# Transformer stack: sparse attention, SSD, gated convolution, feed-forward layers, adaptive modulation

A Trainium2 kernel in raw Bass, and a series of changes to it. Each change is traced through the code, then its result is given.

The kernel streams weight panels through four `raw` slots that SP fills by DMA; ACT rounds each panel into `whi`, DVE makes the remainder `wlo`, and PE multiplies with three hi/lo matmuls per block. Attention runs as two hardware loops of four trips, each with eight units u that pass through scores, masking, exponentials, transposes and value products, using PSUM banks 0 to 6. Beside those loops Pool sums eight slices of the modulation product into `ada_acc`, PE spreads each slice into `bank[7]`, and DVE copies it into `mod`. The later phases are feed-forward layers, a chunked SSD scan and a gated convolution, with many buffers overlaid in one arena. The engines are ordered against each other by explicit semaphores, and `Chain` counts the instructions that an engine passes to it so that the engine can wait for itself.

## The inputs

The reference program's inputs, by name, type and shape:

~~~text
x: float32 [1, 512, 1024]
norm_gains: float32 [2, 4, 1024]
nsa_w_in: float32 [1, 1024, 2608]
nsa_cmp_pos: float32 [1, 2, 32, 64]
nsa_cmp_w1: float32 [1, 2, 2048, 256]
nsa_cmp_w2: float32 [1, 2, 256, 64]
nsa_w_out: float32 [1, 1024, 1024]
ssd_w_in: float32 [1, 1024, 5152]
ssd_conv_w: float32 [1, 4, 3072]
ssd_conv_b: float32 [1, 3072]
ssd_dt_bias: float32 [1, 32]
ssd_a_log: float32 [1, 32]
ssd_d: float32 [1, 32]
ssd_norm_w: float32 [1, 2048]
ssd_w_out: float32 [1, 2048, 1024]
ffn_w_up: float32 [2, 1024, 5632]
ffn_conv_w: float32 [2, 3, 5632]
ffn_conv_b: float32 [2, 5632]
ffn_w_down: float32 [2, 2816, 1024]
c_2: float32 [1, 1024]
ada_w_2: float32 [1, 1024, 6144]
ada_b_2: float32 [1, 6144]
norm_gains_2: float32 [1, 4, 1024]
conv_w_in_2: float32 [1, 1024, 3072]
conv_w_2: float32 [1, 3, 1024]
conv_w_out_2: float32 [1, 1024, 1024]
attn_w_qkv_2: float32 [0, 1024, 3072]
attn_rel_bias_2: float32 [0, 16, 513]
attn_w_out_2: float32 [0, 1024, 1024]
ffn_w_gate_up_2: float32 [1, 1024, 5632]
ffn_w_down_2: float32 [1, 2816, 1024]
~~~

## The kernel

This version passes the check below. Parts that the changes do not touch are left out, as marked.

~~~python
from contextlib import ExitStack
import numpy as np
import concourse.bass as bass
from concourse import mybir
F32 = mybir.dt.float32
F32R = mybir.dt.float32r
ALU = mybir.AluOpType
ACT = mybir.ActivationFunctionType
AX = mybir.AxisListType
P = 128
S = 512
NT = S // P
D = 1024
KD = D // P
FH = 2816
KF = FH // P
HALF_F = KF // 2
HD = 64
NQ = 8
NC = (S - 32) // 16 + 1
SH = 32
CH = 24
NZ = 16
EPS = 1e-6
NEG = -1e30
QSCALE = HD ** -0.5
ADA_SLICE = 768
ADA_SLICES = 6 * D // ADA_SLICE
PHASES = [
# ... lines 30 to 33 left out
START, COUNT, BLOCKS, PER_TILE, DRAM_AT = {}, {}, {}, {}, {}
PANEL_BLOCKS = []
# ... lines 36 to 45 left out
TOTAL = len(PANEL_BLOCKS)
N8, N11 = _at8, _at11
OPERANDS = [("NSA_IN", 8), ("NSA_OUT", 8), ("UP1", 8), ("DOWN1", KF), ("SSD_IN", 8), ("SSD_OUT", NZ),
            ("UP2", 8), ("DOWN2", KF), ("CONV_IN", 8), ("CONV_OUT", 8), ("UP3", 8), ("DOWN3", KF)]
XT = {}
# ... lines 51 to 54 left out
EV, MV = {}, {}
# ... lines 56 to 65 left out
PARAMS = [("gains", 64), ("gains2", 32), ("ssd_w", CH * 4), ("ssd_b", CH), ("ffn_w", 2 * 44 * 3), ("ffn_b", 2 * 44),
          ("dskip", NZ), ("norm_w", NZ), ("c", KD), ("ada_b", 48), ("pos", 32), ("w2", 256), ("cw", 8 * 3)]
COL = {}
# ... lines 69 to 72 left out
NPAR = _n
class Chain:
    def __init__(self, eng, sem):
        self.eng, self.sem, self.n, self.off = eng, sem, 0, 0
    def __call__(self, ins):
        ins.then_inc(self.sem, 1)
        self.n += 1
        return self.n + self.off
    def wait(self, value=None):
        self.eng.wait_ge(self.sem, self.n + self.off if value is None else value)
def static(i):
    return isinstance(i, int)
def walk(eng, n, step, chain=None, per=0):
# ... lines 86 to 117 left out
def build(nc, w8, w11, xT, params, heads, w_cmp, w_ada, out, stop=None):
    with ExitStack() as ctx:
        def sem(name):
            return ctx.enter_context(nc.semaphore(name))
# ... lines 122 to 134 left out
        RAWW = HALF_F * P
# ... lines 136 to 144 left out
        par = sb("par", [P, NPAR])
        hpar = sb("hpar", [SH, 4])
        small = sb("small", [P, 32])
        csil = sb("csil", [P, KD])
# ... lines 149 to 153 left out
        def at(kb):
            return arena + int(kb * 1024)
# ... lines 156 to 160 left out
        UP = 516
# ... lines 162 to 181 left out
        mcmp = sb("mcmp", [P, NT, NC], F32, at(113))
        stat = sb("stat", [P, 2, 32], F32, at(113.75))
        ada_acc = sb("ada_acc", [P, ADA_SLICE], F32, at(114))
        ada_w = sb("ada_w", [P, 2, ADA_SLICE], F32, at(117))
# ... lines 186 to 189 left out
        ylo = sb("ylo", [P, NZ, S], F32R, at(16))
        xdt = sb("xdt", [P, SH, HD], F32, at(0))
        xdec = sb("xdec", [P, SH, HD], F32, at(8))
        state = sb("state", [P, SH, HD], F32, at(16))
        btok = sb("btok", [P, 4, P], F32, at(24))
        ebuf = sb("ebuf", [P, 2, S], F32, at(26))
        usum = sb("usum", [P, P], F32, at(30))
        smask = sb("smask", [P, P], F32, at(30.5))
        cbuf = sb("cbuf", [P, P], F32, at(31))
        xbuf = sb("xbuf", [P, 2, S], F32, at(112))
        spad = sb("spad", [P, UP], F32, at(116))
        cacc = sb("cacc", [P, 2, S], F32, at(118.25))
        dtt = sb("dtt", [SH, 2, S], F32, at(122.25))
        dtk = sb("dtk", [P, NT, 2, SH], F32, at(126.25))
        acs = sb("acs", [P, 3, SH], F32, at(127.25))
        dw = sb("dw", [SH, 5, S], F32, at(0))
        cc = sb("cc", [P, KD, S], F32, at(32))
        cy = sb("cy", [P, KD, S], F32, at(48))
        yc_hi = sb("yc_hi", [P, KD, S], F32R, at(64))
        yc_lo = sb("yc_lo", [P, KD, S], F32R, at(80))
        m_conv = sb("m_conv", [P, KD, S], F32, at(96))
        cpad = sb("cpad", [P, UP], F32, at(112))
        cyt = sb("cyt", [P, 2, S], F32, at(115))
        bank = [ctx.enter_context(nc.psum_tensor(f"bank{k}", [P, 512], F32)) for k in range(8)]
        stat_ps, bc_ps = bank[5], bank[4]
        s_raw = [sem(f"raw_landed{k}") for k in range(4)]
        s_in = sem("inputs_landed")
        s_const = sem("constants_made")
        s_carry = [sem(f"waits_taken_{e}") for e in ("sp", "dve", "pool")]
        s_hi = sem("weight_hi_made")
        s_lo = sem("weight_lo_made")
        s_pe = sem("panels_multiplied")
        s_ev = sem("in_tiles_taken")
        s_m = sem("out_tiles_taken")
        s_xh = sem("operand_hi_made")
        s_xt = sem("operand_lo_made")
        s_h = sem("residual_updated")
        s_sa = sem("squares_made")
# ... lines 228 to 251 left out
        s_S = sem("scores_made")
        s_sc = sem("scores_masked")
        s_nb = sem("negative_max_made")
        s_e = sem("exps_made")
        s_P = sem("probs_scaled")
        s_T = sem("probs_turned")
        s_tv = sem("turned_kept_dve")
        s_ta = sem("turned_kept_act")
        s_pv = sem("pv_made")
        s_ada_w = [sem(f"ada_w_landed{k}") for k in range(2)]
        s_ada = sem("ada_slices_summed")
        s_adap = sem("ada_slices_spread")
        s_csil = sem("c_silu")
        s_cacc = sem("conv_sums_made")
        s_cv = sem("conv_silu_made")
        s_dt = sem("dt_steps")
        s_dta = sem("dt_act_steps")
        s_dtp = sem("dt_turned")
        s_dtk = sem("dt_kept")
        s_xtp = sem("x_turned")
        s_xd = sem("x_dt_made")
        s_bt = sem("b_kept")
        s_ac = sem("cumsums_made")
        s_acv = sem("cumsums_kept")
        s_dec = sem("decays_made")
        s_xdec = sem("x_decayed")
        s_cb = sem("cb_made")
        s_cbk = sem("cb_kept")
        s_lb = sem("cumsums_spread")
        s_ein = sem("segments_made")
        s_ee = sem("segment_exps")
        s_xe = sem("spread_exps")
        s_w = sem("ssd_weights_made")
        s_cx = sem("c_scaled")
        s_y = sem("y_made")
# ... lines 287 to 290 left out
        def col(name, k=0, rows=P):
            c = COL[name] + k
            return par[0:rows, c:c + 1]
        block = ctx.enter_context(nc.Block())
        def psum_ap(t):
            return bank[t][:, :]
        @block.sync
        def _(sp):
            sp.dma_start(h[:, 0:4, :], xT[:, 0:4, :]).then_inc(s_in, 16)
            sp.dma_start(h[:, 4:8, :], xT[:, 4:8, :]).then_inc(s_in, 16)
            sp.dma_start(par[:, :], params).then_inc(s_in, 16)
            sp.dma_start(hpar[:, 0:2], heads).then_inc(s_in, 16)
            def load(name, c, i):
                g = START[name] + c
                nb = BLOCKS[name]
                if g >= 4 or not static(i):
                    sp.wait_ge(s_raw[g % 4], 16 * (g // 4) + 16 * i)
                    if not static(i):
                        sp.sem_inc(s_carry[0], 1)
                    sp.wait_ge(s_lo, g - 3 + 4 * i)
                    if not static(i):
                        sp.sem_inc(s_carry[0], 1)
                src = (w8 if nb == 8 else w11)[DRAM_AT[name] + c + 4 * i]
                sp.dma_start(raw[g % 4][:, 0:nb * P], src).then_inc(s_raw[g % 4], 16)
            for name, n, _, _ in PHASES:
                walk(sp, n, lambda c, i: load(name, c, i))
            sp.wait_ge(s_out, 16 * 8)
        @block.gpsimd
        def _(pool):
            chain = Chain(pool, s_pool)
            chain(pool.memset(ident[:, :], 0.0))
# ... lines 322 to 349 left out
            def ada_load(k, s):
                pool.dma_start(ada_w[:, k % 2, :], w_ada[s, k]).then_inc(s_ada_w[k % 2], 16)
            pool.wait_ge(s_csil, 1)
            before = chain.n
            per = 2 * KD - 1
            with pool.Fori(0, ADA_SLICES) as s:
                chain.off = s * per
                chain.wait()
                ada_load(0, s)
                ada_load(1, s)
                for k in range(KD):
                    pool.wait_ge(s_ada_w[k % 2], 16 * (k // 2 + 1) + 16 * (KD // 2) * s)
                    pool.sem_inc(s_carry[2], 1)
                    if k == 0:
                        done = chain(pool.tensor_scalar(ada_acc[:, :], ada_w[:, 0, :], csil[:, 0:1], 1.0,
                                                        ALU.mult, ALU.mult))
                    else:
                        chain(pool.tensor_scalar(ada_w[:, k % 2, :], ada_w[:, k % 2, :], csil[:, k:k + 1], 1.0,
                                                 ALU.mult, ALU.mult))
                        chain.wait()
                        ins = pool.tensor_tensor(ada_acc[:, :], ada_acc[:, :], ada_w[:, k % 2, :], ALU.add)
                        if k < KD - 1:
                            done = chain(ins)
                        else:
                            ins.then_inc(s_ada, 1)
                            pool.wait_ge(s_ada, s + 1)
                            pool.sem_inc(s_carry[2], 1)
                            chain(pool.memset(small[:, 31:32], 0.0))
                    if k + 2 < KD:
                        pool.wait_ge(s_pool, done)
                        ada_load(k + 2, s)
                pool.wait_ge(s_adap, s + 1)
            assert chain.n - before == per, (chain.n - before, per)
            chain.n = before + per * ADA_SLICES
            chain.off = 0
            add_squares(KD)
            add_squares(KD)
            pool.wait_ge(s_pe, START["SSD_IN"] + 41)
            chain(pool.memset(usum[:, :], 1.0))
            chain(pool.memset(smask[:, :], 0.0))
            chain.wait()
# ... lines 391 to 396 left out
            for c in range(NT):
                tok = slice(c * P, (c + 1) * P)
                if c < NT - 1:
# ... lines 400 to 403 left out
                    for k in range(4):
                        hs = slice(8 * k, 8 * k + 8)
                        pool.tensor_tensor(xdec[:, hs, :], xdt[:, hs, :],
                                           acs[:, 1, hs].unsqueeze(2).to_broadcast([P, 8, HD]),
                                           ALU.mult).then_inc(s_xdec, 1)
                if c > 0:
# ... lines 410 to 421 left out
        def _(pe):
            def stats_a(q):
                pe.wait_ge(s_sq, q + 1)
                if q:
                    pe.wait_ge(s_ms, q)
                for t in range(NT):
                    mm = pe.matmul(stat_ps[:, t:t + 1], ssum[:, t * P:(t + 1) * P], ones[:, 0:1],
                                   start=True, stop=True)
                mm.then_inc(s_stat, 1)
            def stats_b(q):
                pe.wait_ge(s_diag, q + 1)
                if q:
                    pe.wait_ge(s_rb, q)
                pe.matmul(bc_ps[:, :], ones[:, :], tmp[:, 0, :], start=True, stop=True).then_inc(s_bc, 1)
            def gemm(name, hi, lo, taken, taken_at, q=None, panels=None, others=()):
                st, nb, per = START[name], BLOCKS[name], PER_TILE[name]
                n = panels or COUNT[name]
                nbank = 4 if per == 1 else 2
                for s_, v in others:
                    pe.wait_ge(s_, v)
                def weights(c, i):
                    pe.wait_ge(s_lo, st + c + 1 + 4 * i)
                def bank_free(c, i):
                    t = c // per
                    if not static(i) or t >= nbank:
                        pe.wait_ge(taken, taken_at + t - nbank + 1 + (4 // per) * i)
                def block_of(c, kb, bk):
                    w = (st + c) % 2
                    k = kb + nb * (c % per)
                    first, last = k == 0, k == nb * per - 1
                    cols = slice(kb * P, (kb + 1) * P)
                    pe.matmul(bk, whi[w][:, cols], hi[:, k, :], start=first, stop=False)
                    pe.matmul(bk, whi[w][:, cols], lo[:, k, :], start=False, stop=False)
                    return pe.matmul(bk, wlo[w][:, cols], hi[:, k, :], start=False, stop=last)
                def step(c, i):
                    bk = psum_ap((c // per) % nbank)
                    if c in (0, 1) and static(i) and per == 1:
                        if c == 0:
                            weights(1, 0)
                            for kb in range(nb):
                                pe.wait_ge(s_xt, XT[name] + kb + 1)
                                for cc_ in (0, 1):
                                    mm = block_of(cc_, kb, psum_ap(cc_))
# ... lines 465 to 472 left out
                    for kb in range(nb):
                        if static(i) and c < per:
                            pe.wait_ge(s_xt, XT[name] + kb + nb * c + 1)
                        mm = block_of(c, kb, bk)
                    mm.then_inc(s_pe, 1)
                    if static(i) and c == 2 and q is not None:
                        stats_b(q)
                walk(pe, n, step)
# ... lines 481 to 525 left out
            pe.wait_ge(s_v, 1)
            pe.wait_ge(s_gtp, 1)
            for j in range(2):
                with pe.Fori(4 * j, 4 * j + 4) as t:
                    def scores(u):
                        qt, a = u // 2, u % 2
                        rows = slice(a * HD, (a + 1) * HD)
                        n = (qt + 1) * P
                        q_ = qst[rows, qt * P:(qt + 1) * P]
                        if u:
                            pe.wait_ge(s_sc, u + 8 * t)
                        pe.matmul(bank[0][:, 0:n], q_, qkv[rows, 12 + j, 0:n], start=True, stop=True)
                        pe.matmul(bank[1][:, 0:n], q_, qkv[rows, 14 + j, 0:n], start=True, stop=True)
                        pe.matmul(bank[2][:, 0:NC], q_, kct[rows, j, :], start=True, stop=True).then_inc(s_S, 1)
                    def turn(u):
                        qt = u // 2
                        pe.wait_ge(s_P, 1 + u + 8 * t)
                        if u:
                            pe.wait_ge(s_tv, u + 8 * t)
                            pe.wait_ge(s_ta, u + 8 * t)
                        for r in range(2):
                            for kb in range(qt + 1):
                                ks = slice(kb * P, (kb + 1) * P)
                                pe.transpose(bank[3 + r][:, ks], pbuf[:, u % 2, r, ks], ident[:, :])
                        pe.transpose(bank[5][0:NC, 0:P], pcmp[:, u % 2, 0:NC], ident[:, :]).then_inc(s_T, 1)
                    def pv(u):
                        qt, a = u // 2, u % 2
                        o = bank[6][a * HD:(a + 1) * HD, qt * P:(qt + 1) * P]
                        pe.wait_ge(s_tv, 1 + u + 8 * t)
                        pe.wait_ge(s_ta, 1 + u + 8 * t)
                        if u == 0:
                            pe.wait_ge(s_xt, XT["NSA_OUT"] + t)
                        g = 2 * j + a
                        for r in range(2):
                            for kb in range(qt + 1):
                                pe.matmul(o, vtok[:, kb, r * 256 + g * HD:r * 256 + (g + 1) * HD],
                                          pt[:, u % 2, r, kb * P:(kb + 1) * P], start=r == 0 and kb == 0, stop=False,
                                          skip_group_check=True)
                        pe.matmul(o, vct[:, g, :], ptc[:, u % 2, :], start=False, stop=True,
                                  skip_group_check=True).then_inc(s_pv, 1)
                    pe.wait_ge(s_qst, 1 + t)
                    scores(0)
                    for u in range(8):
                        if u < 7:
                            scores(u + 1)
                        turn(u)
                        if u:
                            pv(u - 1)
                    pv(7)
                    pe.wait_ge(s_ada, 1 + t)
                    for f in range(ADA_SLICE // P):
                        mm = pe.matmul(bank[7][:, f:f + 1], ada_acc[:, f * P:(f + 1) * P], ones[:, 0:1],
                                       start=True, stop=True)
                    mm.then_inc(s_adap, 1)
            outs = [(s_ev, EV["UP1"]), (s_sc, 64), (s_tv, 64), (s_ta, 64)]
            gemm("NSA_OUT", xhi, xlo, s_m, MV["NSA_OUT"], others=outs)
            stats_a(Q_NSA_POST)
            stats_b(Q_NSA_POST)
            gemm("UP1", xhi, xlo, s_ev, EV["UP1"], Q_F1_PRE, others=[(s_m, 8)])
            gemm("DOWN1", hid_hi, hid_lo, s_m, MV["DOWN1"], others=[(s_ev, EV["SSD_IN"])])
# ... lines 586 to 590 left out
            for t in range(NT):
                for r in range(2):
                    mm = pe.transpose(bank[5][:, (2 * t + r) * SH:(2 * t + r + 1) * SH],
                                      dtt[:, r, t * P:(t + 1) * P], ident[0:SH, 0:SH])
            mm.then_inc(s_dtp, 1)
            pe.wait_ge(s_const, 2)
            pe.wait_ge(s_cv, 40)
            pe.wait_ge(s_ev, EV["UP2"])
            for c in range(NT):
# ... lines 600 to 616 left out
                dta = dtk[:, c, 1, :]
                pe.matmul(bank[5][:, 0:SH], usum[:, :], dta, start=True, stop=True)
                pe.matmul(bank[5][:, SH:2 * SH], ones[:, :], dta, start=True, stop=True).then_inc(s_ac, 1)
                pe.wait_ge(s_xd, 4 * (c + 1))
                for g in range(4):
                    G = 4 * c + g
# ... lines 623 to 626 left out
                    for v in range(2):
                        U = 2 * G + v
# ... lines 629 to 641 left out
                    for v in range(2):
                        U = 2 * G + v
# ... lines 644 to 688 left out
        def _(act):
            chain = Chain(act, s_act)
            def weight_hi(g, i):
                if g >= TOTAL:
                    return
                n = PANEL_BLOCKS[g] * P
                act.wait_ge(s_raw[g % 4], 16 * (g // 4 + 1) + 16 * i)
                if g >= 2:
                    act.wait_ge(s_pe, g - 1 + 4 * i)
                act.activation(whi[g % 2][:, 0:n], raw[g % 4][:, 0:n], ACT.Copy).then_inc(s_hi, 1)
            def stats_root(q):
                act.wait_ge(s_ms, q + 1)
                act.activation(root, ms, ACT.Sqrt).then_inc(s_sqrt, 1)
            def stats_keep(q):
                act.wait_ge(s_bc, q + 1)
                act.activation(rstd_b[:, :], bc_ps[:, :], ACT.Copy).then_inc(s_rb, 1)
            added = [0]
            def square(src, j, n):
                need = added[0] + (max(1, j - 2) if j >= 2 else 0)
                if need:
                    act.wait_ge(s_pa, need)
                act.activation(sqr[:, j % 2, :], src, ACT.Square).then_inc(s_sa, 1)
                if j == n - 1:
                    added[0] += n - 1
# ... lines 713 to 726 left out
                def step(c, i):
                    weight_hi(st + c + 2, i)
                    if c % per == per - 1:
                        t = c // per
                        act.wait_ge(s_pe, st + c + 1 + 4 * i)
                        act.activation(m[:, t + (4 // per) * i, :], psum_ap(t % (4 if per == 1 else 2)), ACT.Copy)\
                            .then_inc(s_m, 1)
                walk(act, COUNT[name], step)
            def operands(name, gain, updated):
                for j in range(KD):
                    if updated is not None:
                        act.wait_ge(s_h, updated + j + 1)
                    act.activation(xhi[:, j, :], h[:, j, :], ACT.Copy, scale=gain(j)).then_inc(s_xh, 1)
                    square(h[:, j, :], j, KD)
            def ffn_post(gates_before, hidden_before):
                def post(c, i):
                    t = c // 2 + 2 * i
                    if c % 2 == 0:
                        act.wait_ge(s_cg, gates_before + t + 1)
                        act.activation(sg[:, :], tmp[:, 0, :], ACT.Silu).then_inc(s_sg, 1)
                    else:
                        act.wait_ge(s_hid, hidden_before + t + 1)
                        act.activation(hid_hi[:, c // 2 + 2 * i, :], hid[:, :], ACT.Copy).then_inc(s_xh, 1)
                return post
# ... lines 751 to 779 left out
            for j in range(2):
                with act.Fori(4 * j, 4 * j + 4) as t:
                    def exps(u):
# ... lines 783 to 790 left out
                        act.activation(pcmp[:, b, 0:NC], pcmp[:, b, 0:NC], ACT.Exp, scale=QSCALE,
                                       bias=stat[:, b, 6:7], accum_out=stat[:, b, 10:11]).then_inc(s_e, 1)
                    def keep(u):
                        n = (u // 2 + 1) * P
                        act.wait_ge(s_T, 1 + u + 8 * t)
                        if u >= 2:
                            act.wait_ge(s_pv, u - 1 + 8 * t)
                        act.activation(ptc[:, u % 2, :], bank[5][0:NC, 0:P], ACT.Copy)
                        act.activation(pt[:, u % 2, 1, 0:n], bank[4][:, 0:n], ACT.Copy).then_inc(s_ta, 1)
                    exps(0)
                    for u in range(8):
# ... lines 802 to 815 left out
            def ssd_post(c, i):
                if c < 40:
                    act.wait_ge(s_cacc, c + 1 + 4 * i)
                    act.activation(ssd_dst(c, i), cacc[:, c % 2, :], ACT.Silu).then_inc(s_cv, 1)
            st = START["SSD_IN"]
            zone = {"z": False}
            def ssd_dst(c, i):
                return zb[:, c - 24 + 4 * i, :] if zone["z"] else cv[:, c + 4 * i, :]
            def ssd_step(c, i):
                weight_hi(st + c + 2, i)
                if static(i) and c == 0:
                    stats_root(Q_SSD_PRE)
                    return
                if static(i) and c == 1:
                    stats_keep(Q_SSD_PRE)
                    ssd_post(0, 0)
                ssd_post(c, i)
# ... lines 833 to 840 left out
            for c in range(NT):
# ... lines 842 to 848 left out
                if c:
                    act.wait_ge(s_stk, 4 * c)
                act.activation(acs[:, 1:3, :], acs[:, 1:3, :], ACT.Exp).then_inc(s_dec, 1)
                for g in range(4):
                    G = 4 * c + g
# ... lines 854 to 857 left out
                    for v in range(2):
                        U = 2 * G + v
# ... lines 860 to 866 left out
            def group_squares(g):
                act.wait_ge(s_yk, 12 + g + 1)
                for j in range(4):
                    square(zb[:, 4 * g + j, :], j, 4)
# ... lines 871 to 899 left out
            def conv_post(c, i):
                if c >= 16:
                    act.wait_ge(s_hid, 2 * KF + NZ + KD + c - 16 + 1)
                    act.activation(yc_hi[:, c - 16, :], cyt[:, c % 2, :], ACT.Copy).then_inc(s_xh, 1)
# ... lines 904 to 912 left out
            def up3_post(c, i):
                if c % 2 == 0:
                    act.wait_ge(s_pe, START["UP3"] + c + 1 + 4 * i)
                    if not static(i) or c >= 2:
                        act.wait_ge(s_hid, base_t + c // 2 + 2 * i)
                    act.activation(sg[:, :], psum_ap(c % 4), ACT.Silu).then_inc(s_sg, 1)
                else:
                    act.wait_ge(s_hid, base_t + c // 2 + 1 + 2 * i)
                    act.activation(hid_hi[:, c // 2 + 2 * i, :], hid[:, :], ACT.Copy).then_inc(s_xh, 1)
# ... lines 922 to 930 left out
        def _(dve):
            chain = Chain(dve, s_dve)
            def weight_lo(g, i):
                if g >= TOTAL:
                    return
                n = PANEL_BLOCKS[g] * P
                dve.wait_ge(s_hi, g + 1 + 4 * i)
                dve.tensor_tensor(wlo[g % 2][:, 0:n], raw[g % 4][:, 0:n], whi[g % 2][:, 0:n].bitcast(F32),
                                  ALU.subtract).then_inc(s_lo, 1)
            def stats(q, width):
                dve.wait_ge(s_stat, q + 1)
                dve.tensor_scalar(ms, stat_ps[:, 0:4], 1.0 / width, EPS, ALU.mult, ALU.add).then_inc(s_ms, 1)
                dve.wait_ge(s_sqrt, q + 1)
                chain(dve.reciprocal(rt, root))
                chain.wait()
                dve.tensor_tensor(tmp[:, 0, :].rearrange("p (a b) -> p a b", a=NT),
                                  ident[:, :].unsqueeze(1).to_broadcast([P, NT, P]),
                                  rt.unsqueeze(2).to_broadcast([P, NT, P]), ALU.mult).then_inc(s_diag, 1)
            def operand_lo(name, j, gain):
                dve.wait_ge(s_xh, XT[name] + j + 1)
                dve.scalar_tensor_tensor(out=xlo[:, j, :], in0=h[:, j, :], scalar=gain(j),
                                         in1=xhi[:, j, :].bitcast(F32), op0=ALU.mult, op1=ALU.subtract)\
                    .then_inc(s_xt, 1)
            def update(q, m, post_gain, name=None, pre_gain=None):
                dve.wait_ge(s_rb, q + 1)
# ... lines 956 to 986 left out
            def ffn_up(name, layer, xt_at, tile_at, q):
                st, ev = START[name], EV[name]
                def lo_of(c, i):
                    dve.wait_ge(s_xh, xt_at + c // 2 + 1 + 2 * i)
                    dve.tensor_tensor(hid_lo[:, c // 2 + 2 * i, :], hid[:, :],
                                      hid_hi[:, c // 2 + 2 * i, :].bitcast(F32), ALU.subtract).then_inc(s_xt, 1)
                def step(c, i):
                    weight_lo(st + c + 2, i)
# ... lines 995 to 1008 left out
                    def wc(tap):
                        return par[:, bass.ds(COL["ffn_w"] + 3 * k + tap, 1)]
# ... lines 1011 to 1038 left out
            def nsa_take(c, i):
                dve.wait_ge(s_pe, c + 1 + 4 * i)
                if static(i) and c == 16:
                    dve.tensor_tensor(gt[:, :], bank[0][0:48, :], rstd_b[0:48, :], ALU.mult).then_inc(s_ev, 1)
                else:
                    dve.tensor_tensor(qkv[:, c + 4 * i, :], psum_ap(c % 4), rstd_b[:, :], ALU.mult)\
                        .then_inc(s_ev, 1)
            def nsa_step(c, i):
                weight_lo(START["NSA_IN"] + c + 2, i)
                if static(i) and c == 0:
                    stats(Q_NSA_PRE, D)
                    return
                if static(i) and c == 1:
                    dve.wait_ge(s_rb, 1)
                    nsa_take(0, 0)
                if static(i) and c > 16:
                    return
                nsa_take(c, i)
# ... lines 1057 to 1085 left out
            for j in range(2):
                before, per = chain.n, 8 * 3 + 2
                with dve.Fori(4 * j, 4 * j + 4) as t:
                    chain.off = (t - 4 * j) * per
                    def masked(u):
                        qt, b = u // 2, u % 2
                        n = (qt + 1) * P
                        dve.wait_ge(s_S, 1 + u + 8 * t)
                        if u >= 2:
                            dve.wait_ge(s_T, u - 1 + 8 * t)
                        dve.sem_inc(s_carry[1], 1)
                        for r in range(2):
                            dve.tensor_tensor_reduce(pbuf[:, b, r, 0:n], bank[r][:, 0:n], mbig[:, S - n:S], 1.0,
                                                     -3e38, ALU.add, ALU.max, stat[:, b, r:r + 1])
                        dve.tensor_tensor_reduce(pcmp[:, b, 0:NC], bank[2][:, 0:NC], mcmp[:, qt, :], 1.0,
                                                 -3e38, ALU.add, ALU.max, stat[:, b, 2:3]).then_inc(s_sc, 1)
                        dve.wait_ge(s_sc, 1 + u + 8 * t)
                        dve.tensor_scalar(stat[:, b, 4:7], stat[:, b, 0:3], -QSCALE, None, ALU.mult)\
                            .then_inc(s_nb, 1)
                    def scaled(u):
                        qt, b = u // 2, u % 2
                        n = (qt + 1) * P
                        dve.wait_ge(s_e, 3 + 3 * u + 24 * t)
                        chain(dve.reciprocal(stat[:, b, 12:15], stat[:, b, 8:11]))
                        hd = (8 * j + 4 * b) - 4 * j
                        gsel = gtok[:, qt, bass.ds(3 * hd + 3 * t + 1, 2)]
                        gcmp = gtok[:, qt, bass.ds(3 * hd + 3 * t, 1)]
                        chain.wait()
                        dve.tensor_tensor(stat[:, b, 16:18], stat[:, b, 12:14], gsel, ALU.mult)
                        if qt == 0:
                            chain(dve.scalar_tensor_tensor(out=stat[:, b, 18:19], in0=stat[:, b, 14:15],
                                                           scalar=rowok[:, 0:1], in1=gcmp,
                                                           op0=ALU.mult, op1=ALU.mult))
                        else:
                            chain(dve.tensor_tensor(stat[:, b, 18:19], stat[:, b, 14:15], gcmp, ALU.mult))
                        chain.wait()
                        chain(dve.tensor_scalar(pcmp[:, b, 0:NC], pcmp[:, b, 0:NC], stat[:, b, 18:19], None,
                                                ALU.mult))
                        dve.tensor_scalar(pbuf[:, b, 0, 0:n], pbuf[:, b, 0, 0:n], stat[:, b, 16:17], None, ALU.mult)
                        dve.tensor_scalar(pbuf[:, b, 1, 0:n], pbuf[:, b, 1, 0:n], stat[:, b, 17:18], None,
                                          ALU.mult).then_inc(s_P, 1)
                    def keep(u):
                        n = (u // 2 + 1) * P
                        dve.wait_ge(s_T, 1 + u + 8 * t)
                        if u >= 2:
                            dve.wait_ge(s_pv, u - 1 + 8 * t)
                        dve.tensor_copy(pt[:, u % 2, 0, 0:n], bank[3][:, 0:n]).then_inc(s_tv, 1)
                    dve.tensor_copy(qst[:, :], qkv[:, t, :]).then_inc(s_qst, 1)
                    masked(0)
# ... lines 1135 to 1137 left out
                        if u:
                            keep(u - 1)
                        scaled(u)
                    keep(7)
                    dve.wait_ge(s_xh, XT["NSA_OUT"] + 1 + t)
                    chain(dve.tensor_tensor(xlo[:, t, :], bank[6][:, :], xhi[:, t, :].bitcast(F32), ALU.subtract))
                    dve.wait_ge(s_adap, 1 + t)
                    chain(dve.tensor_copy(mod[:, bass.ds(6 * t, 6)], bank[7][:, 0:6]))
                    chain.wait()
                    dve.tensor_copy(stat[:, 0, 31:32], stat[:, 0, 16:17]).then_inc(s_xt, 1)
                assert chain.n - before == per, (chain.n - before, per)
                chain.n, chain.off = before + 4 * per, 0
            chain(dve.tensor_tensor(mod[:, :], mod[:, :], par[:, COL["ada_b"]:COL["ada_b"] + 48], ALU.add))
            chain.wait()
            g2 = par[:, COL["gains2"]:COL["gains2"] + 32].rearrange("p (a k) -> p a k", a=4)
            md = mod[:, :].rearrange("p (a k) -> p a k", a=6)
            for f in range(2):
                chain(dve.tensor_scalar(gmod[:, 2 * f, :], md[:, 3 * f + 1, :], 1.0, None, ALU.add))
                chain.wait()
# ... lines 1157 to 1163 left out
            chain.wait()
            ffn_up("UP1", 0, XT["DOWN1"], 0, Q_F1_PRE)
            project_out("DOWN1", m_x)
            stats(Q_F1_POST, D)
# ... lines 1168 to 1172 left out
            def ssd_take(c, i):
                dve.wait_ge(s_pe, st + c + 1 + 4 * i)
                if c == 40:
                    dve.tensor_tensor(dw[:, 0, :], bank[0][0:SH, :], rstd_b[0:SH, :], ALU.mult).then_inc(s_ev, 1)
                    return
                if not static(i) or c >= 2:
                    dve.wait_ge(s_cv, c - 1 + 4 * i)
                if zone["z"]:
# ... lines 1181 to 1203 left out
            def ssd_step(c, i):
                weight_lo(st + c + 2, i)
                if static(i) and c == 0:
                    stats(Q_SSD_PRE, D)
                    return
                if static(i) and c == 1:
                    dve.wait_ge(s_rb, Q_SSD_PRE + 1)
                    ssd_take(0, 0)
                ssd_take(c, i)
# ... lines 1213 to 1245 left out
            for c in range(NT):
# ... lines 1247 to 1261 left out
                chain.wait()
                dve.tensor_tensor(acs[:, 1, :], acs[:, 2, :], acs[:, 0, :], ALU.subtract).then_inc(s_acv, 1)
                dve.wait_ge(s_dec, c + 1)
                def segments(g, v):
                    U = 8 * c + 2 * g + v
# ... lines 1267 to 1269 left out
                    for k in range(4):
                        hd = 8 * g + 4 * v + k
                        ins = dve.scalar_tensor_tensor(
                            out=ebuf[:, v, k * P:(k + 1) * P], in0=bank[v][:, k * P:(k + 1) * P],
                            scalar=acs[:, 0, hd:hd + 1], in1=smask[:, :], op0=ALU.subtract, op1=ALU.add)
                    ins.then_inc(s_ein, 1)
                def weights(g, v):
                    U = 8 * c + 2 * g + v
                    dve.wait_ge(s_ee, U + 1)
                    dve.wait_ge(s_cbk, 4 * c + g + 1)
                    dve.tensor_tensor(ebuf[:, v, :].rearrange("p (a l) -> p a l", a=4),
                                      ebuf[:, v, :].rearrange("p (a l) -> p a l", a=4),
                                      cbuf[:, :].unsqueeze(1).to_broadcast([P, 4, P]), ALU.mult).then_inc(s_w, 1)
                for g in range(4):
                    G = 4 * c + g
# ... lines 1285 to 1297 left out
                    if c < NT - 1:
# ... lines 1299 to 1303 left out
                        else:
                            chain(dve.tensor_tensor(state[:, hs, :], state[:, hs, :],
                                                    acs[:, 2, hs].unsqueeze(2).to_broadcast([P, 8, HD]), ALU.mult))
                            chain.wait()
                            dve.tensor_tensor(state[:, hs, :], state[:, hs, :], pr, ALU.add).then_inc(s_stk, 1)
            for g in range(4):
# ... lines 1310 to 1314 left out
                for j in range(4 * g, 4 * g + 4):
                    dve.wait_ge(s_xh, XT["SSD_OUT"] + j + 1)
                    dve.tensor_tensor(ylo[:, j, :], zb[:, j, :], yhi[:, j, :].bitcast(F32), ALU.subtract)\
                        .then_inc(s_xt, 1)
            project_out("SSD_OUT", m_x)
            stats(Q_SSD_POST, D)
            update(Q_SSD_POST, m_x, lambda j: col("gains", 40 + j), "UP2", lambda j: col("gains", 48 + j))
            chain(dve.memset(upad[:, :, 0:2], 0.0))
            chain.wait()
            ffn_up("UP2", 1, XT["DOWN2"], KF, Q_F2_PRE)
            project_out("DOWN2", m_x)
            stats(Q_F2_POST, D)
            update(Q_F2_POST, m_x, lambda j: col("gains", 56 + j))
            def modulated(q, f, name):
                stats(q, D)
                dve.wait_ge(s_rb, q + 1)
                def low(j):
                    dve.wait_ge(s_xh, XT[name] + j + 1)
                    dve.scalar_tensor_tensor(out=xlo[:, j, :], in0=tmp[:, j % 2, :],
                                             scalar=mod[:, 24 * f + j:24 * f + j + 1],
                                             in1=xhi[:, j, :].bitcast(F32), op0=ALU.add, op1=ALU.subtract)\
                        .then_inc(s_xt, 1)
                for j in range(KD):
                    if j >= 2:
                        dve.wait_ge(s_xt, XT[name] + j - 1)
                    dve.scalar_tensor_tensor(out=tmp[:, j % 2, :], in0=h[:, j, :], scalar=gmod[:, 2 * f, j:j + 1],
                                             in1=rstd_b[:, :], op0=ALU.mult, op1=ALU.mult).then_inc(s_hid, 1)
                    if j:
                        low(j - 1)
                low(KD - 1)
            modulated(Q_CONV_PRE, 0, "CONV_IN")
            chain(dve.memset(cpad[:, 0:2], 0.0))
            chain.wait()
            st, ev = START["CONV_IN"], EV["CONV_IN"]
            def conv_low(t):
                dve.wait_ge(s_xh, XT["CONV_OUT"] + t + 1)
                dve.tensor_tensor(yc_lo[:, t, :], cyt[:, t % 2, :], yc_hi[:, t, :].bitcast(F32), ALU.subtract)\
                    .then_inc(s_xt, 1)
            for c in range(24):
                weight_lo(st + c + 2, 0)
                dve.wait_ge(s_pe, st + c + 1)
                t = c % 8
                if c < 8:
                    dve.tensor_copy(cc[:, t, :], psum_ap(c % 4)).then_inc(s_ev, 1)
                elif c < 16:
                    dve.wait_ge(s_ev, ev + 8)
                    chain.wait()
                    dve.tensor_tensor(cpad[:, 2:2 + S], psum_ap(c % 4), cc[:, t, :], ALU.mult).then_inc(s_ev, 1)
                    dve.wait_ge(s_ev, ev + c + 1)
                    chain(dve.tensor_scalar(cy[:, t, :], cpad[:, 2:2 + S], col("cw", 3 * t + 2), None, ALU.mult))
                    for tap in (1, 0):
                        chain.wait()
                        chain(dve.scalar_tensor_tensor(out=cy[:, t, :], in0=cpad[:, tap:tap + S],
                                                       scalar=col("cw", 3 * t + tap), in1=cy[:, t, :],
                                                       op0=ALU.mult, op1=ALU.add))
                else:
                    chain.wait()
                    if t >= 2:
                        dve.wait_ge(s_xt, XT["CONV_OUT"] + t - 1)
                    chain(dve.tensor_tensor(cyt[:, t % 2, :], psum_ap(c % 4), cy[:, t, :], ALU.mult))
                    chain.wait()
                    dve.tensor_copy(small[:, 28:29], rt[:, 0:1]).then_inc(s_ev, 1)
                    dve.tensor_copy(small[:, 27:28], rt[:, 0:1]).then_inc(s_hid, 1)
                    if t:
                        conv_low(t - 1)
            conv_low(7)
            project_out("CONV_OUT", m_conv)
            stats(Q_CONV_POST, D)
            update(Q_CONV_POST, m_conv, lambda j: gmod[:, 1, j:j + 1])
            modulated(Q_F3_PRE, 1, "UP3")
            st, ev = START["UP3"], EV["UP3"]
            def low3(c, i):
                t = c // 2 + 2 * i
                dve.wait_ge(s_xh, XT["DOWN3"] + 1 + t)
                dve.tensor_tensor(hid_lo[:, t, :], hid[:, :], hid_hi[:, t, :].bitcast(F32), ALU.subtract)\
                    .then_inc(s_xt, 1)
            def step3(c, i):
                weight_lo(st + c + 2, i)
                if c % 2 == 0:
                    if not static(i) or c:
                        low3(c - 2, i)
                    dve.wait_ge(s_sg, 2 * KF + c // 2 + 1 + 2 * i)
                    dve.tensor_copy(small[:, 28:29], rt[:, 0:1]).then_inc(s_ev, 1)
                else:
                    dve.wait_ge(s_pe, st + c + 1 + 4 * i)
                    dve.wait_ge(s_xt, XT["DOWN3"] + c // 2 + 2 * i)
                    chain(dve.tensor_tensor(hid[:, :], psum_ap(c % 4), sg[:, :], ALU.mult))
                    chain.wait()
                    dve.tensor_copy(small[:, 28:29], rt[:, 0:1]).then_inc(s_ev, 1)
                    dve.tensor_copy(small[:, 27:28], rt[:, 0:1]).then_inc(s_hid, 1)
            walk(dve, 44, step3, chain, 2)
            low3(42, 0)
            project_out("DOWN3", m_x)
            stats(Q_F3_POST, D)
            update(Q_F3_POST, m_x, lambda j: gmod[:, 3, j:j + 1])
def pack(inputs):
    v = {k: np.asarray(a) for k, a in inputs.items()}
    def panels(w):
        k, f = w.shape
        return w.reshape(k // P, P, f // P, P).transpose(2, 1, 0, 3).reshape(f // P, P, k)
    def halves(w):
        k, f = w.shape
        w = w.reshape(2, k // 2 // P, P, f // P, P).transpose(3, 0, 2, 1, 4)
        return w.reshape(2 * f // P, P, k // 2)
    def paired(a, b):
        return np.stack([panels(a), panels(b)], 1).reshape(2 * a.shape[1] // P, P, a.shape[0])
# ... lines 1421 to 1442 left out
    def cols(a):
        return a.reshape(-1, P).T
    def taps(a, tiles):
        return a.reshape(a.shape[0], tiles, P).transpose(2, 1, 0).reshape(P, -1)
    def pair_cols(a):
        return np.stack([a[..., FH:].reshape(-1, KF, P), a[..., :FH].reshape(-1, KF, P)], 2).reshape(-1, 2 * FH)
# ... lines 1449 to 1463 left out
def kernel(**inputs):
# ... lines 1465 to 1468 left out
    for name, a in pack(inputs).items():
        arrays[name] = np.ascontiguousarray(a)
        args.append(nc.dram_tensor(name, arrays[name].shape, F32, kind="ExternalInput").ap())
    out = nc.dram_tensor("out_t", (P, KD, S), F32, kind="ExternalOutput").ap()
# ... lines 1473 to 1476 left out
~~~

## The check

Each version is built for the chip and then run in the instruction-level simulator with its race detector on. The run must end, and the outputs must be finite and agree with the reference within bounds. A version can fail by a data race (a PSUM bank conflict among them), a semaphore race, a deadlock, NaN or inf, wrong values, a read of memory that it has not written, or a refusal by the build. The simulator fills memory that was never written with NaN and refuses most reads of bytes that still belong to an earlier tile.

## Change 1, to the kernel above

This one passes the check and is taken as given; a later change starts from it.

~~~diff
--- before.py
+++ after.py
@@ -305,11 +305,7 @@
                 nb = BLOCKS[name]
                 if g >= 4 or not static(i):
                     sp.wait_ge(s_raw[g % 4], 16 * (g // 4) + 16 * i)
-                    if not static(i):
-                        sp.sem_inc(s_carry[0], 1)
                     sp.wait_ge(s_lo, g - 3 + 4 * i)
-                    if not static(i):
-                        sp.sem_inc(s_carry[0], 1)
                 src = (w8 if nb == 8 else w11)[DRAM_AT[name] + c + 4 * i]
                 sp.dma_start(raw[g % 4][:, 0:nb * P], src).then_inc(s_raw[g % 4], 16)
             for name, n, _, _ in PHASES:
@@ -359,8 +355,8 @@
                 ada_load(1, s)
                 for k in range(KD):
                     pool.wait_ge(s_ada_w[k % 2], 16 * (k // 2 + 1) + 16 * (KD // 2) * s)
-                    pool.sem_inc(s_carry[2], 1)
                     if k == 0:
+                        pool.wait_ge(s_adap, s)
                         done = chain(pool.tensor_scalar(ada_acc[:, :], ada_w[:, 0, :], csil[:, 0:1], 1.0,
                                                         ALU.mult, ALU.mult))
                     else:
@@ -373,7 +369,6 @@
                         else:
                             ins.then_inc(s_ada, 1)
                             pool.wait_ge(s_ada, s + 1)
-                            pool.sem_inc(s_carry[2], 1)
                             chain(pool.memset(small[:, 31:32], 0.0))
                     if k + 2 < KD:
                         pool.wait_ge(s_pool, done)
~~~

## Change 2, to the kernel above

~~~diff
--- before.py
+++ after.py
@@ -540,9 +540,8 @@
                     def turn(u):
                         qt = u // 2
                         pe.wait_ge(s_P, 1 + u + 8 * t)
-                        if u:
-                            pe.wait_ge(s_tv, u + 8 * t)
-                            pe.wait_ge(s_ta, u + 8 * t)
+                        pe.wait_ge(s_tv, u + 8 * t)
+                        pe.wait_ge(s_ta, u + 8 * t)
                         for r in range(2):
                             for kb in range(qt + 1):
                                 ks = slice(kb * P, (kb + 1) * P)
~~~

The change makes the waits on s_tv and s_ta in turn unconditional, so that u == 0 also waits for 8 * t. Two things are to be checked: whether both keep functions can bring s_tv and s_ta to 8 * t before turn(0) of iteration t runs, and whether the transposes into bank[3], bank[4] and bank[5] follow the previous iteration's last reads of them.

In trip t the new waits ask `s_tv` and `s_ta` for 8 * t at u == 0. DVE's `keep(u)` raises `s_tv` once and ACT's `keep(u)` raises `s_ta` once, eight each per trip; the `outs` list asks both for 64 after eight trips. For t = 0 the value is 0 and the wait passes at once. For later trips PE has just run `pv(7)` of trip t - 1, whose waits are 1 + 7 + 8 * (t - 1) = 8 * t on the same two semaphores. The new waits therefore ask only for counts that PE has already seen, and no circle arises.

The transposes of `turn(0)` write `bank[3]`, `bank[4]` and `bank[5]`. The last reads before them are in `keep(7)` of the previous trip: DVE copies `bank[3]` and raises `s_tv`; ACT copies `bank[5]`, then `bank[4]`, in its strict FIFO, and raises `s_ta` on the second copy. Count 8 * t includes both `keep(7)` calls, so all three banks are free. For u of 1 and above the waits are unchanged.

Verdict: it passes the check.

Result: the version passed the check.

## Change 3, on top of change 1

~~~diff
--- before.py
+++ after.py
@@ -215,7 +215,6 @@
         s_raw = [sem(f"raw_landed{k}") for k in range(4)]
         s_in = sem("inputs_landed")
         s_const = sem("constants_made")
-        s_carry = [sem(f"waits_taken_{e}") for e in ("sp", "dve", "pool")]
         s_hi = sem("weight_hi_made")
         s_lo = sem("weight_lo_made")
         s_pe = sem("panels_multiplied")
@@ -261,6 +260,7 @@
         s_ada_w = [sem(f"ada_w_landed{k}") for k in range(2)]
         s_ada = sem("ada_slices_summed")
         s_adap = sem("ada_slices_spread")
+        s_mod = sem("ada_slices_kept")
         s_csil = sem("c_silu")
         s_cacc = sem("conv_sums_made")
         s_cv = sem("conv_silu_made")
@@ -373,7 +373,6 @@
                     if k + 2 < KD:
                         pool.wait_ge(s_pool, done)
                         ada_load(k + 2, s)
-                pool.wait_ge(s_adap, s + 1)
             assert chain.n - before == per, (chain.n - before, per)
             chain.n = before + per * ADA_SLICES
             chain.off = 0
@@ -527,17 +526,15 @@
                         rows = slice(a * HD, (a + 1) * HD)
                         n = (qt + 1) * P
                         q_ = qst[rows, qt * P:(qt + 1) * P]
-                        if u:
-                            pe.wait_ge(s_sc, u + 8 * t)
+                        pe.wait_ge(s_sc, u + 8 * t)
                         pe.matmul(bank[0][:, 0:n], q_, qkv[rows, 12 + j, 0:n], start=True, stop=True)
                         pe.matmul(bank[1][:, 0:n], q_, qkv[rows, 14 + j, 0:n], start=True, stop=True)
                         pe.matmul(bank[2][:, 0:NC], q_, kct[rows, j, :], start=True, stop=True).then_inc(s_S, 1)
                     def turn(u):
                         qt = u // 2
                         pe.wait_ge(s_P, 1 + u + 8 * t)
-                        if u:
-                            pe.wait_ge(s_tv, u + 8 * t)
-                            pe.wait_ge(s_ta, u + 8 * t)
+                        pe.wait_ge(s_tv, u + 8 * t)
+                        pe.wait_ge(s_ta, u + 8 * t)
                         for r in range(2):
                             for kb in range(qt + 1):
                                 ks = slice(kb * P, (kb + 1) * P)
@@ -568,6 +565,7 @@
                             pv(u - 1)
                     pv(7)
                     pe.wait_ge(s_ada, 1 + t)
+                    pe.wait_ge(s_mod, t)
                     for f in range(ADA_SLICE // P):
                         mm = pe.matmul(bank[7][:, f:f + 1], ada_acc[:, f * P:(f + 1) * P], ones[:, 0:1],
                                        start=True, stop=True)
@@ -1088,7 +1086,6 @@
                         dve.wait_ge(s_S, 1 + u + 8 * t)
                         if u >= 2:
                             dve.wait_ge(s_T, u - 1 + 8 * t)
-                        dve.sem_inc(s_carry[1], 1)
                         for r in range(2):
                             dve.tensor_tensor_reduce(pbuf[:, b, r, 0:n], bank[r][:, 0:n], mbig[:, S - n:S], 1.0,
                                                      -3e38, ALU.add, ALU.max, stat[:, b, r:r + 1])
@@ -1139,6 +1136,7 @@
                     dve.wait_ge(s_adap, 1 + t)
                     chain(dve.tensor_copy(mod[:, bass.ds(6 * t, 6)], bank[7][:, 0:6]))
                     chain.wait()
+                    dve.tensor_copy(stat[:, 0, 30:31], stat[:, 0, 16:17]).then_inc(s_mod, 1)
                     dve.tensor_copy(stat[:, 0, 31:32], stat[:, 0, 16:17]).then_inc(s_xt, 1)
                 assert chain.n - before == per, (chain.n - before, per)
                 chain.n, chain.off = before + 4 * per, 0
@@ -1353,7 +1351,6 @@
                     dve.tensor_copy(cc[:, t, :], psum_ap(c % 4)).then_inc(s_ev, 1)
                 elif c < 16:
                     dve.wait_ge(s_ev, ev + 8)
-                    chain.wait()
                     dve.tensor_tensor(cpad[:, 2:2 + S], psum_ap(c % 4), cc[:, t, :], ALU.mult).then_inc(s_ev, 1)
                     dve.wait_ge(s_ev, ev + c + 1)
                     chain(dve.tensor_scalar(cy[:, t, :], cpad[:, 2:2 + S], col("cw", 3 * t + 2), None, ALU.mult))
@@ -1364,8 +1361,6 @@
                                                        op0=ALU.mult, op1=ALU.add))
                 else:
                     chain.wait()
-                    if t >= 2:
-                        dve.wait_ge(s_xt, XT["CONV_OUT"] + t - 1)
                     chain(dve.tensor_tensor(cyt[:, t % 2, :], psum_ap(c % 4), cy[:, t, :], ALU.mult))
                     chain.wait()
                     dve.tensor_copy(small[:, 28:29], rt[:, 0:1]).then_inc(s_ev, 1)
@@ -1392,7 +1387,6 @@
                     dve.tensor_copy(small[:, 28:29], rt[:, 0:1]).then_inc(s_ev, 1)
                 else:
                     dve.wait_ge(s_pe, st + c + 1 + 4 * i)
-                    dve.wait_ge(s_xt, XT["DOWN3"] + c // 2 + 2 * i)
                     chain(dve.tensor_tensor(hid[:, :], psum_ap(c % 4), sg[:, :], ALU.mult))
                     chain.wait()
                     dve.tensor_copy(small[:, 28:29], rt[:, 0:1]).then_inc(s_ev, 1)
~~~

The change removes s_carry, the pool's end-of-slice s_adap wait and three DVE waits around cpad, cyt and hid, adds s_mod, and makes the waits in scores and turn unconditional. Two things are to be checked: whether each rewrite of cpad is ordered after the previous tile's last tap read, and whether rewrites of cyt and hid are ordered after the reads by conv_low and low3.

In the convolution loop, tile t = c - 8 writes `cpad[:, 2:2 + S]`, then three operations read it, the last with tap 0 reading `cpad[:, 0:512]`. Each tap is chained, and `chain.wait()` stands before taps 1 and 0, so tap 0 itself is awaited by neither of these. At c = 9 DVE runs `weight_lo`, waits on `s_pe` for the panel, and takes `dve.wait_ge(s_ev, ev + 8)`. That count comes from the eight `cc` copies of c = 0 to 7 and says nothing of taps, which raise `s_dve`. The write of tile 1 into `cpad` is therefore unordered after tile 0's tap 0 read: a data race. The detector's rule is what breaks.

`cyt` and `hid` are faults too. From t = 2 (c = 18) the `cyt` write follows a wait on `s_pe` and a `chain.wait()`, neither of which covers `conv_low(t - 2)`, which raises `s_xt`. In `step3`, `low3` likewise raises `s_xt`, now unawaited before `hid` is rewritten. Both come later in DVE's program than c = 9, so `cpad` is met first.

Verdict: it fails with a data race.

Result: the version failed with a data race.

~~~text
RaceCondition: Single-core race (core 0)
WRITE(cpad_125) without proper synchronization with prior op READ(cpad_125) which is DVE instruction #2386, but this WRITE is only synchronized with DVE instructions through #2385.
Prior Instruction I-12119 : DVE TensorScalarPtr wait:S[dve_chain]>=716 out=[dt.float32@cy_121_set:[[4096, 128], [1, 512]]] in=[dt.float32@cpad_125_set:[[516, 128], [1, 512]], dt.float32@par_64_set+944:[[968, 128], [1, 1]], dt.float32@cy_121_set:[[4096, 128], [1, 512]]] op0=AluOpType.mult reverse0=False op1=AluOpType.add reverse1=False apply_transpose=False is_tensor_scalar_addr=False is_scalar_tensor_tensor=True is_tensor_tensor_scan=False negate_second_output=False  update:S[dve_chain]++1
[cut]
~~~

## Change 4, to the kernel above

~~~diff
--- before.py
+++ after.py
@@ -261,6 +261,7 @@
         s_ada_w = [sem(f"ada_w_landed{k}") for k in range(2)]
         s_ada = sem("ada_slices_summed")
         s_adap = sem("ada_slices_spread")
+        s_mod = sem("ada_slices_kept")
         s_csil = sem("c_silu")
         s_cacc = sem("conv_sums_made")
         s_cv = sem("conv_silu_made")
@@ -359,6 +360,8 @@
                 ada_load(1, s)
                 for k in range(KD):
                     pool.wait_ge(s_ada_w[k % 2], 16 * (k // 2 + 1) + 16 * (KD // 2) * s)
+                    if k == 0:
+                        pool.wait_ge(s_adap, s)
                     pool.sem_inc(s_carry[2], 1)
                     if k == 0:
                         done = chain(pool.tensor_scalar(ada_acc[:, :], ada_w[:, 0, :], csil[:, 0:1], 1.0,
@@ -378,7 +381,6 @@
                     if k + 2 < KD:
                         pool.wait_ge(s_pool, done)
                         ada_load(k + 2, s)
-                pool.wait_ge(s_adap, s + 1)
             assert chain.n - before == per, (chain.n - before, per)
             chain.n = before + per * ADA_SLICES
             chain.off = 0
@@ -532,8 +534,7 @@
                         rows = slice(a * HD, (a + 1) * HD)
                         n = (qt + 1) * P
                         q_ = qst[rows, qt * P:(qt + 1) * P]
-                        if u:
-                            pe.wait_ge(s_sc, u + 8 * t)
+                        pe.wait_ge(s_sc, u + 8 * t)
                         pe.matmul(bank[0][:, 0:n], q_, qkv[rows, 12 + j, 0:n], start=True, stop=True)
                         pe.matmul(bank[1][:, 0:n], q_, qkv[rows, 14 + j, 0:n], start=True, stop=True)
                         pe.matmul(bank[2][:, 0:NC], q_, kct[rows, j, :], start=True, stop=True).then_inc(s_S, 1)
@@ -573,6 +574,7 @@
                             pv(u - 1)
                     pv(7)
                     pe.wait_ge(s_ada, 1 + t)
+                    pe.wait_ge(s_mod, t)
                     for f in range(ADA_SLICE // P):
                         mm = pe.matmul(bank[7][:, f:f + 1], ada_acc[:, f * P:(f + 1) * P], ones[:, 0:1],
                                        start=True, stop=True)
@@ -1144,6 +1146,7 @@
                     dve.wait_ge(s_adap, 1 + t)
                     chain(dve.tensor_copy(mod[:, bass.ds(6 * t, 6)], bank[7][:, 0:6]))
                     chain.wait()
+                    dve.tensor_copy(stat[:, 0, 30:31], stat[:, 0, 16:17]).then_inc(s_mod, 1)
                     dve.tensor_copy(stat[:, 0, 31:32], stat[:, 0, 16:17]).then_inc(s_xt, 1)
                 assert chain.n - before == per, (chain.n - before, per)
                 chain.n, chain.off = before + 4 * per, 0
~~~

The change moves the pool's s_adap wait from the slice's end to before the k == 0 write, adds s_mod between DVE's mod copy and PE's ada matmuls, and makes the s_sc wait in scores unconditional. Two things are to be checked: whether the k == 0 write of ada_acc follows PE's reads of the previous slice, and whether the matmuls into bank[7] follow DVE's previous read of it.

Before the k == 0 write, Pool now takes `pool.wait_ge(s_adap, s)`. PE raises `s_adap` once per trip on the last of 768 // 128 = 6 matmuls over `ada_acc`, and matmuls finish in program order, so count s means slices 0 to s - 1 are read. Without the end-of-slice wait Pool may load the next slice early, but those DMAs touch `ada_w`, guarded by the trip's opening `chain.wait()`. There is no circle: PE's trip s - 1 needs `s_ada` at s, raised in slice s - 1, and `s_mod` at s - 1, raised in DVE's trip s - 2.

DVE chains its copy of `bank[7]` into `mod`, takes `chain.wait()`, then issues the copy that raises `s_mod`. `pe.wait_ge(s_mod, t)` puts trip t's matmuls after t such copies, so `bank[7]` is free. That extra copy is unchained, so `per` stays 8 * 3 + 2 = 26.

In `scores(0)` the wait is `s_sc` at 8 * t. DVE raises it eight times per trip and awaits it in `masked`, before raising `s_qst` to 1 + t, which PE takes first. It is already met.

Verdict: it passes the check.

Result: the version passed the check.
